# Gated-sigmoid streaming kernel: one row per partition per tile, six in-place slots, and a shorter set of declared dependencies

A Trainium2 kernel in Tile, reviewed for correctness before it was run.

## The reference

~~~python
import numpy as np
def setup_inputs():
    return {
        "x": np.random.randn(8192, 8192).astype(np.float32),
    }
def reference(x: np.ndarray) -> np.ndarray:
    a, b = np.split(x, 2, axis=-1)
    return a * (1 / (1 + np.exp(-b)))
import numpy as _np_drawn
_drawn = setup_inputs
def setup_inputs():
    _np_drawn.random.seed(32211537)
    return _drawn()
~~~

## The kernel before

This version passed the check below.

~~~python
from contextlib import ExitStack
import concourse.bass as bass
import concourse.tile as tile
from concourse import mybir
from concourse._compat import with_exitstack
def _tiles(ctx, tc, x, out):
    nc = tc.nc
    P = nc.NUM_PARTITIONS
    DEP = mybir.DependencyInfo(mybir.DependencyClass.Sync, mybir.DependencyReason.DATA)
    fp32 = mybir.dt.float32
    SIG = mybir.ActivationFunctionType.Sigmoid
    n_rows, n_cols = x.shape
    half = n_cols // 2
    R = 2
    SLOTS = 2
    n_tiles = n_rows // (P * R)
    x_g = x.rearrange("(g p h r) m -> g h p (r m)", p=P, h=2, r=R)
    out_g = out.rearrange("(g p h r) m -> g h p (r m)", p=P, h=2, r=R)
    pool = ctx.enter_context(tc.tile_pool(name="io", bufs=1))
    xs = [pool.tile([P, R * n_cols], fp32, name=f"x_sb{k}") for k in range(SLOTS)]
    os = [pool.tile([P, R * half], fp32, name=f"o_sb{k}") for k in range(SLOTS)]
    whole = [(0, 8)]
    rows = [(0, 4), (4, 8)]
    cut = half // 16 * 3
    few_and_most = [(0, 8, 0, cut), (0, 8, cut, half)]
    fourths = [(k, k + 2, k % 4 * half // 4, (k % 4 + 2) * half // 4) for k in range(0, 8, 2)]
    loads = [whole] * n_tiles
    works = [few_and_most] * n_tiles
    stores = [whole] * n_tiles
    behind = [0] * n_tiles
    loads[0] = stores[0] = rows
    works[0] = works[-1] = fourths
    stores[-1] = [(0, 4), (4, 6), (6, 8)]
    behind[-1] = 1
    def meet(a, b):
        return a[0] < b[1] and b[0] < a[1]
    traced = [[] for _ in range(SLOTS)]
    load_of, mul_of, store_of = {}, {}, {}
    def place(i, ins, *needs):
        kept = {n.ins.name for n in needs}
        for e in traced[i % SLOTS]:
            if e.ins.name not in kept:
                tc.declare_no_dep(ins.ins, e.ins, reason="follows from the waits that are kept")
        traced[i % SLOTS].append(ins)
        tc.keep_in_program_order(ins)
        return ins
    def load(i):
        for lo, hi in loads[i]:
            c = slice(lo * n_cols // 4, hi * n_cols // 4)
            free = [m for w, m in mul_of.get(i - SLOTS, []) if meet(w, (lo, hi))]
            ins = nc.sync.dma_start(out=xs[i % SLOTS][:, c], in_=x_g[i // 2, i % 2, :, c], single_packet=True)
            load_of.setdefault(i, []).append(((lo, hi), place(i, ins, *free)))
    def store(i, lo, hi):
        c = slice(lo * half // 4, hi * half // 4)
        ins = nc.scalar.dma_start(out=out_g[i // 2, i % 2, :, c], in_=os[i % SLOTS][:, c], single_packet=True)
        done = [m for w, m in mul_of[i] if meet(w, (lo, hi))]
        store_of.setdefault(i, []).append(((lo, hi), place(i, ins, *done)))
    def work(i, lo, hi, near, far):
        rows = xs[i % SLOTS].rearrange("p (r h m) -> p r h m", r=R, h=2)
        packed = os[i % SLOTS].rearrange("p (r m) -> p r m", r=R)
        r, c = slice(lo // 4, (hi + 3) // 4), slice(near, far)
        b = rows[:, r, 1, c]
        landed = [s for w, s in load_of[i] if meet(w, (lo, hi))]
        gone = [s for w, s in store_of.get(i - SLOTS, []) if meet(w, (lo, hi))]
        by_sigmoid = 0 < i < n_tiles - 1
        needs = [*landed, *(gone if by_sigmoid else ())]
        sig = place(i, nc.scalar.activation(out=b, in_=b, func=SIG), *needs)
        engine = nc.gpsimd if far == cut and i > 1 else nc.vector
        mul = engine.tensor_mul(out=packed[:, r, c], in0=rows[:, r, 0, c], in1=b)
        if by_sigmoid:
            for s in gone:
                tc.add_manual_dep(sig.ins, s.ins.name, DEP, reason="frees the output slot")
        place(i, mul, sig, *(() if by_sigmoid else gone))
        mul_of.setdefault(i, []).append(((lo, hi), mul))
    for i in range(SLOTS):
        load(i)
    for i in range(n_tiles):
        due = list(stores[i])
        for k, piece in enumerate(works[i]):
            work(i, *piece)
            ready = works[i][k - behind[i]][1] if k >= behind[i] else 0
            while len(stores[i]) > 1 and k < len(works[i]) - 1 and due[0][1] <= ready:
                store(i, *due.pop(0))
        if i + SLOTS < n_tiles:
            load(i + SLOTS)
        for lo, hi in due:
            store(i, lo, hi)
def _launch_early(nc):
    SP = mybir.EngineType.SP
    entry, body = (b.instructions for b in nc.main_func.blocks[:2])
    load = next(i for i in body if i.engine == SP and i.opcode == "DMACopy")
    assert not load.sync_info.on_wait
    body.remove(load)
    where = next(k for k, i in enumerate(entry) if i.engine == SP and i.opcode == "Drain")
    entry.insert(where, load)
def _close_on_sync(nc):
    SP, POOL = mybir.EngineType.SP, mybir.EngineType.Pool
    ACT = mybir.EngineType.Activation
    block = nc.main_func.blocks[2].instructions
    waits = block[0]
    assert waits.engine == SP and waits.opcode == "Drain" and len(waits.sync_info.on_wait) > 1
    pool = [i for i in block if i.engine == POOL]
    drain1, gather1, release1, reset, clear, drain2, gather2, release2 = pool
    assert reset.is_reset_sema and clear.opcode == "ISA"
    others = [i for i in block[1:] if i.engine != POOL]
    arrive = [i for i in others[: len(others) // 2] if i.opcode == "Drain"]
    assert len(arrive) == 4
    body = nc.main_func.blocks[1].instructions
    last = [i for i in body if i.engine == ACT and i.opcode == "DMACopy"][-1].sync_info.on_update[0].id
    final = [w for w in waits.sync_info.on_wait if w.id == last]
    assert len(final) == 1
    def event(engine, wait, update=()):
        return mybir.InstEventSemaphore(
            name=nc.get_next_instruction_name(),
            engine=engine,
            debug=waits.debug,
            sync_info=mybir.SyncInfo(on_wait=[wait], on_update=list(update)),
        )
    n = len(block)
    for lo, hi in ((reset.reset_range_start, last), (last + 1, reset.reset_range_stop)):
        if lo < hi:
            nc.gpsimd.sem_clear(range(lo, hi))
    clears = block[n:]
    assert clears and all(i.opcode == "ISA" for i in clears)
    back = mybir.SyncUpdate(
        sync_type="semaphore",
        id=last,
        ant_name=final[0].ant_name,
        update_mode="sem-sub-imm",
        update_value=final[0].wait_value,
        update_reg=None,
    )
    block[:] = [
        *arrive,
        drain1,
        gather1,
        *(event(POOL, w) for w in waits.sync_info.on_wait if w.id != last),
        reset,
        *clears,
        drain2,
        event(SP, final[0], [back]),
    ]
@with_exitstack
def kernel_body(
    ctx: ExitStack,
    tc: tile.TileContext,
    x: bass.AP,
    out: bass.AP,
):
    nc = tc.nc
    with ExitStack() as pools:
        _tiles(pools, tc, x, out)
    tc.close()
    tc.compile()
    _launch_early(nc)
    _close_on_sync(nc)
_INS = ['x']
_OUTS = [((8192, 4096), 'float32')]
def kernel(**inputs):
    import numpy as _np
    import concourse.bacc as _bacc
    import concourse.tile as _tile
    from concourse import mybir as _mybir
    from concourse.bass_utils import run_bass_kernel_spmd as _run
    nc = _bacc.Bacc("TRN2", target_bir_lowering=False, num_devices=1)
    arrays, args = {}, []
    for name in _INS:
        a = _np.ascontiguousarray(inputs[name])
        if a.dtype.kind in "iu":
            a = a.astype(_np.int64)
        arrays[f"in_{name}_dram"] = a
        args.append(nc.dram_tensor(f"in_{name}_dram", a.shape, _mybir.dt.from_np(a.dtype), kind="ExternalInput").ap())
    for i, (shape, dtype) in enumerate(_OUTS):
        dt = _mybir.dt.from_np(_np.dtype(dtype))
        args.append(nc.dram_tensor(f"out_{i}_dram", shape, dt, kind="ExternalOutput").ap())
    with _tile.TileContext(nc) as tc:
        kernel_body(tc, *args)
    r = _run(nc, [arrays], core_ids=[0])
    got = tuple(r.results[0][f"out_{i}_dram"] for i in range(len(_OUTS)))
    return got[0]
~~~

## The change

The kernel streams 64 tiles of 128 rows through six SBUF slots of 32 KiB per partition, in place of two large slots with separate output tiles. The sigmoid overwrites the gate half, VectorE multiplies into the value half, and the store leaves straight from there, so no output buffer is needed and loads can run six tiles ahead. Only one chain of waits per slot is kept: load, sigmoid, multiply, store, next load. The first and last tiles are worked in two halves to shorten the start and the tail.

~~~diff
--- before.py
+++ after.py
@@ -10,33 +10,17 @@
     fp32 = mybir.dt.float32
     SIG = mybir.ActivationFunctionType.Sigmoid
     n_rows, n_cols = x.shape
     half = n_cols // 2
-    R = 2
-    SLOTS = 2
-    n_tiles = n_rows // (P * R)
-    x_g = x.rearrange("(g p h r) m -> g h p (r m)", p=P, h=2, r=R)
-    out_g = out.rearrange("(g p h r) m -> g h p (r m)", p=P, h=2, r=R)
+    SLOTS = 6
+    n_tiles = n_rows // P
+    x_g = x.rearrange("(g p r) m -> g r p m", p=P, r=4)
+    out_g = out.rearrange("(g p r) m -> g r p m", p=P, r=4)
     pool = ctx.enter_context(tc.tile_pool(name="io", bufs=1))
-    xs = [pool.tile([P, R * n_cols], fp32, name=f"x_sb{k}") for k in range(SLOTS)]
-    os = [pool.tile([P, R * half], fp32, name=f"o_sb{k}") for k in range(SLOTS)]
-    whole = [(0, 8)]
-    rows = [(0, 4), (4, 8)]
-    cut = half // 16 * 3
-    few_and_most = [(0, 8, 0, cut), (0, 8, cut, half)]
-    fourths = [(k, k + 2, k % 4 * half // 4, (k % 4 + 2) * half // 4) for k in range(0, 8, 2)]
-    loads = [whole] * n_tiles
-    works = [few_and_most] * n_tiles
-    stores = [whole] * n_tiles
-    behind = [0] * n_tiles
-    loads[0] = stores[0] = rows
-    works[0] = works[-1] = fourths
-    stores[-1] = [(0, 4), (4, 6), (6, 8)]
-    behind[-1] = 1
-    def meet(a, b):
-        return a[0] < b[1] and b[0] < a[1]
+    xs = [pool.tile([P, n_cols], fp32, name=f"x_sb{k}") for k in range(SLOTS)]
+    ends = {0, n_tiles - 1}
     traced = [[] for _ in range(SLOTS)]
-    load_of, mul_of, store_of = {}, {}, {}
+    load_of, store_of = {}, {}
     def place(i, ins, *needs):
         kept = {n.ins.name for n in needs}
         for e in traced[i % SLOTS]:
             if e.ins.name not in kept:
@@ -44,48 +28,27 @@
         traced[i % SLOTS].append(ins)
         tc.keep_in_program_order(ins)
         return ins
     def load(i):
-        for lo, hi in loads[i]:
-            c = slice(lo * n_cols // 4, hi * n_cols // 4)
-            free = [m for w, m in mul_of.get(i - SLOTS, []) if meet(w, (lo, hi))]
-            ins = nc.sync.dma_start(out=xs[i % SLOTS][:, c], in_=x_g[i // 2, i % 2, :, c], single_packet=True)
-            load_of.setdefault(i, []).append(((lo, hi), place(i, ins, *free)))
-    def store(i, lo, hi):
-        c = slice(lo * half // 4, hi * half // 4)
-        ins = nc.scalar.dma_start(out=out_g[i // 2, i % 2, :, c], in_=os[i % SLOTS][:, c], single_packet=True)
-        done = [m for w, m in mul_of[i] if meet(w, (lo, hi))]
-        store_of.setdefault(i, []).append(((lo, hi), place(i, ins, *done)))
-    def work(i, lo, hi, near, far):
-        rows = xs[i % SLOTS].rearrange("p (r h m) -> p r h m", r=R, h=2)
-        packed = os[i % SLOTS].rearrange("p (r m) -> p r m", r=R)
-        r, c = slice(lo // 4, (hi + 3) // 4), slice(near, far)
-        b = rows[:, r, 1, c]
-        landed = [s for w, s in load_of[i] if meet(w, (lo, hi))]
-        gone = [s for w, s in store_of.get(i - SLOTS, []) if meet(w, (lo, hi))]
-        by_sigmoid = 0 < i < n_tiles - 1
-        needs = [*landed, *(gone if by_sigmoid else ())]
-        sig = place(i, nc.scalar.activation(out=b, in_=b, func=SIG), *needs)
-        engine = nc.gpsimd if far == cut and i > 1 else nc.vector
-        mul = engine.tensor_mul(out=packed[:, r, c], in0=rows[:, r, 0, c], in1=b)
-        if by_sigmoid:
-            for s in gone:
-                tc.add_manual_dep(sig.ins, s.ins.name, DEP, reason="frees the output slot")
-        place(i, mul, sig, *(() if by_sigmoid else gone))
-        mul_of.setdefault(i, []).append(((lo, hi), mul))
+        ins = nc.sync.dma_start(out=xs[i % SLOTS], in_=x_g[i // 4, i % 4])
+        load_of[i] = place(i, ins, *store_of.get(i - SLOTS, ()))
+    def work(i, near, far):
+        a = xs[i % SLOTS][:, near:far]
+        b = xs[i % SLOTS][:, half + near : half + far]
+        sig = place(i, nc.scalar.activation(out=b, in_=b, func=SIG), load_of[i])
+        mul = place(i, nc.vector.tensor_mul(out=a, in0=a, in1=b), sig)
+        ins = nc.scalar.dma_start(out=out_g[i // 4, i % 4, :, near:far], in_=a)
+        store_of.setdefault(i, []).append((ins, mul))
+    def pieces(i):
+        return [(0, half // 2), (half // 2, half)] if i in ends else [(0, half)]
     for i in range(SLOTS):
         load(i)
     for i in range(n_tiles):
-        due = list(stores[i])
-        for k, piece in enumerate(works[i]):
+        for piece in pieces(i):
             work(i, *piece)
-            ready = works[i][k - behind[i]][1] if k >= behind[i] else 0
-            while len(stores[i]) > 1 and k < len(works[i]) - 1 and due[0][1] <= ready:
-                store(i, *due.pop(0))
+        store_of[i] = [place(i, ins, mul) for ins, mul in store_of[i]]
         if i + SLOTS < n_tiles:
             load(i + SLOTS)
-        for lo, hi in due:
-            store(i, lo, hi)
 def _launch_early(nc):
     SP = mybir.EngineType.SP
     entry, body = (b.instructions for b in nc.main_func.blocks[:2])
     load = next(i for i in body if i.engine == SP and i.opcode == "DMACopy")
~~~

## The check

The check is the build for the chip, then a run in the instruction-level simulator with its race detector on. The run must end, and the outputs must be finite and agree with the reference within bounds. The ways it can end:

A. it passes
B. a data race: two accesses to the same memory (SBUF, PSUM or DRAM) that nothing orders, a PSUM bank conflict among them
C. a semaphore race: a wait that different increments can meet, or an increment or clear that is not ordered with a wait and can change what the wait sees
D. deadlock or hang: instructions wait on each other for ever, whether the build finds the cycle, the simulator stops, or the run times out
E. NaN or inf turns up in an output or on the way
F. wrong values: finite, but they differ from the reference by more than the check allows
G. a read of memory that was never written or still holds another tile's data, or an access out of bounds
H. the build refuses the kernel: no space, an operand or instruction that the hardware rules do not allow, or a check of the builder such as low-precision accumulation
I. the chip stops the program with an error

## The review, before the run

**Slot reuse (SBUF).** `place` removes every dependency within a slot except the named ones, so the kept chain must cover every pair.
- The load writes all of `xs[i % SLOTS]`.
- The activation rewrites `b` and keeps `load_of[i]`.
- The multiply reads `a` and `b`, writes `a`, and keeps `sig`. Its read of loaded `a` is ordered through load → sig → mul.
- The store reads `a` and keeps its own `mul`.
- `load(i + 6)` keeps `store_of[i]`. Store completion follows mul, sig and load of tile i, so the overwrites of both `a` and `b` are ordered.

`store_of[i]` first holds `(ins, mul)` pairs. It is replaced by plain instructions before `load(i + SLOTS)` reads it. For tile 0 both half-stores are kept, so load 6 waits for both.

**End tiles.** Pieces are columns 0:2048 and 2048:4096 of `a`, with 4096:6144 and 6144:8192 of `b`. They are disjoint, so the second sigmoid and multiply do not conflict with the first store.

The first store is traced in `work` but passed to `place` only after the second piece. It is therefore declared independent of a sigmoid and multiply traced after it, which is true of the bytes. If the order pin follows call order, ACT runs sig, sig, store, store. If it follows trace order, ACT runs sig, store, sig, store. Neither makes a cycle, because the second sigmoid needs only the load. A builder that rejects a late pin would fail here.

**DMA semaphores.** There are 64 loads and 62 + 4 = 66 stores, 130 DMAs in all. If eight hardware lanes are dealt in turn, steady state puts `L(i+6)` on the lane of `L(i+2)`. The kept wait on store i does not imply that `L(i+2)` has landed.

The Trainium skill's DMA page warns that two DMAs in flight on one semaphore can satisfy each other's waits. The old two-slot version never reached this overlap. Tile generates all semaphores and must order reuse of a lane. The pairs in question lie in different slots, so no `declare_no_dep` touches them. Such a wait always points to an earlier DMA, so it cannot deadlock.

**`_launch_early`.** The first SP DMA is load 0, with empty history and an unused lane, so `assert not load.sync_info.on_wait` holds. Its target is touched by nothing in the entry block.

**`_close_on_sync`.** The final ACT DMA is the last half-store. SP never waits for it in the body, so its lane must appear once in the drain's waits. About 17 DMAs on that lane give 272, and the same value is used for the wait and the subtraction. Pool waits for the other semaphores after all four engines arrive, then clears around `last`. GpSimd has no body work now, but the tail picks Pool instructions from the closing barrier, not from the body.

**Space.** 6 × 32 KiB = 192 KiB per partition, equal to the old 2 × (64 + 32). The skill's SBUF page gives about 208 KiB usable.

**Indices.** `"(g p r) m -> g r p m"` with r=4 gives g=16. `i // 4` and `i % 4` cover 64 tiles once, and `x` and `out` use the same map. Rows are 32 KiB contiguous, shorter than the 64 KiB rows that passed before. Dropping `single_packet` changes no bytes.

**Operands.** In-place fp32 multiply has identical output and `in0` patterns. Both inputs start at partition 0. GpSimd no longer computes.

**Numerics.** It is the same Sigmoid and fp32 product as before, with every read byte loaded first.

**Deadlock.** SP's `L(i+6)` needs store i. ACT's store i needs mul i, which needs sig i, earlier on ACT, which needs load i, earlier on SP. All waits point backwards.

Least trust: lane reuse with six loads in flight, then the late `place` of the end tiles' stores.

A 0.79, B 0.04, C 0.06, D 0.03, E 0.01, F 0.01, G 0.01, H 0.04, I 0.01

Forecast: A

## The result

The version deadlocked.

~~~text
DeadlockException: Deadlock detected!
  line 140, in kernel: kernel_body(tc, *args)
  line 117, in kernel_body: tc.compile()
~~~

## The repair

A later version passed the same check. Against the failing version:

~~~diff
--- before.py
+++ after.py
@@ -37,7 +37,7 @@
         sig = place(i, nc.scalar.activation(out=b, in_=b, func=SIG), load_of[i])
         mul = place(i, nc.vector.tensor_mul(out=a, in0=a, in1=b), sig)
         ins = nc.scalar.dma_start(out=out_g[i // 4, i % 4, :, near:far], in_=a)
-        store_of.setdefault(i, []).append((ins, mul))
+        store_of.setdefault(i, []).append(place(i, ins, mul))
     def pieces(i):
         return [(0, half // 2), (half // 2, half)] if i in ends else [(0, half)]
     for i in range(SLOTS):
@@ -45,7 +45,6 @@
     for i in range(n_tiles):
         for piece in pieces(i):
             work(i, *piece)
-        store_of[i] = [place(i, ins, mul) for ins, mul in store_of[i]]
         if i + SLOTS < n_tiles:
             load(i + SLOTS)
 def _launch_early(nc):
~~~

## Why

**The fault.** `work` creates a store but does not place it:

`ins = nc.scalar.dma_start(out=out_g[i // 4, i % 4, :, near:far], in_=a)`
`store_of.setdefault(i, []).append((ins, mul))`

The placing comes after all pieces of the tile:

`store_of[i] = [place(i, ins, mul) for ins, mul in store_of[i]]`

With one piece the order of creation and the order of placing agree. They differ only where `i in ends`, for tiles 0 and 63, which have two pieces. For tile 0, after `load(0)`:

- created: sig1, mul1, store1, sig2, mul2, store2
- placed: sig1, mul1, sig2, mul2, store1, store2

In creation order, store1 stands before sig2, and both are issued through `nc.scalar`. In placing order, sig2 stands before store1.

**What the late call changes.** `place` does two things, and both depend on when it is called.

- It calls `tc.keep_in_program_order(ins)`. The call for sig2 now precedes the call for store1. If the pin chains instructions in call order, store1, which was created first, must wait for sig2, which was created later.
- It declares `ins` free of every entry already in the slot's `traced` list that is not among its needs. When sig2 and mul2 are placed, `traced[0]` holds load 0, sig1 and mul1 (and, for mul2, sig2), but not store1. So neither is declared free of store1 when it is placed. When store1 is placed, the list also holds sig2 and mul2, so the pairs are declared with store1 as the first argument. Everywhere else in the code the first argument is the later instruction.

So any wait that the tracker gives sig2 or mul2 on store1 is not removed by a declaration naming it as the later one. All of them touch the same tile `xs[0]`, store1 in columns disjoint from those of sig2 and mul2.

**The likely cycle.** In creation order store1 is the earlier holder and sig2 the later waiter, likely through creation order itself. A pin in call order asks the reverse: store1 waits for sig2. A wait by sig2 on store1 then closes the loop directly. Such a loop would fit the "Deadlock detected!" raised under `tc.compile()`.

**The repair.** `append(place(i, ins, mul))` places each store as soon as it is created, and the late list comprehension is deleted. The two lines are one change. Creation order and placing order now agree for every instruction: sig1, mul1, store1, sig2, mul2, store2. When sig2 and mul2 are placed, store1 is already in `traced`, so each is declared free of it, which is true of the bytes.

This cures the fault and does not hide it. The waits for data are the same: each store keeps its `mul`, and `load(i + SLOTS)` keeps every store of tile i.

**What does not cause it alone.** The repair leaves the six slots, the in-place sigmoid and multiply, the rearranges, the missing `single_packet`, `_launch_early` and `_close_on_sync` as they were, and the check passes. None of these alone is therefore the cause. The last two functions also run after `tc.compile()`, where the build stopped.

**What is not settled.** The message names no instruction. It does not show whether tile 0 or tile 63 is stuck, or which wait closes the cycle against the pin. The repair moves the pin and the declarations together, so their shares cannot be told apart. Placing only the pin early, or only the declarations, was not run.

## On a chip

The build stopped at `tc.compile()`, so no program existed to reach a chip. What a chip would do with a sigmoid that waits for a store placed behind it on the same engine was not run. The Trainium skill's PSUM page calls the ScalarE queue strict FIFO but sets apart instructions that run on the sequencer itself, so it does not settle the matter for a DMA. That the cycle has this form is not shown.

## The review in hindsight

The review found the place and let it go. It wrote "The first store is traced in `work` but passed to `place` only after the second piece", ranked it second under least trust, and gave D only 0.03.

The step that went wrong is "Neither makes a cycle, because the second sigmoid needs only the load." It took the call order and the trace order as alternatives and did not ask what follows if the builder holds to one for the pin and to the other for dependencies. "Needs only the load" is true of the bytes and of the argument list of `place`. But that list only names which entries of `traced` are not cut; an instruction missing from `traced` is not cut by that call.

The code shows this by writing out `traced[0]` at each call. When sig2 is placed, the list is load 0, sig1, mul1, with no store1. The review did notice that store1 was "declared independent of a sigmoid and multiply traced after it", but judged only whether that was true of the bytes. It did not look for the opposite declaration, which is missing.

The deadlock paragraph then closed with "All waits point backwards" after tracing only the middle-tile chain. The end tiles are the only ones where the two orders differ.

Its findings on space, indices and slot reuse agree with the repair, which left those parts alone.

## What to carry to other kernels

Where a helper both pins an instruction in order and cuts its dependencies, write the creation order beside the order of the helper's calls for every trip with more than one piece. If the two differ on one engine, treat it as a possible deadlock when the kernel is built, even if the bytes are disjoint. Where such a helper is meant to cut a pair's dependency because the kept waits already order it, check also that the later instruction is declared free of the earlier one, in that direction, at a time when the earlier one is already in the list.
